# A change to a kernel

A Trainium2 kernel in Tile for eight cores. Each change is traced through the code before it is run; then its result is given, and at the end why.

## The inputs

From the reference program:

~~~python
D_MODEL = 1024
BATCH = 1
SEQ = 1024
DEPTH = 1
N_MIXERS = 3
CHUNK = 64
Q_BLOCK = 128
RMS_EPS = 1e-6
LN_EPS = 1e-5
CONV_WIDTH = D_MODEL
CONV_K = 31
FOX_HEAD_DIM = 64
FOX_HEADS = D_MODEL // FOX_HEAD_DIM
FOX_WIDTH = FOX_HEADS * FOX_HEAD_DIM
SSM_WIDTH = D_MODEL
SSM_GROUP = 16
SSM_GROUPS = SSM_WIDTH // SSM_GROUP
SSM_STATE = 64
DT_MIN = 1e-3
DT_MAX = 1e-1
N_CONV_LAYERS = len(range(0, DEPTH, N_MIXERS))
N_FOX_LAYERS = len(range(1, DEPTH, N_MIXERS))
N_SSM_LAYERS = len(range(2, DEPTH, N_MIXERS))
kernel_name = "interleaved_conv_fox_s5_trunk"
~~~

The reference program's inputs, by name, type and shape, before any split over the cores:

~~~text
x: bfloat16 [1, 1024, 1024]
norm_g: bfloat16 [1, 1024]
a_w_in: bfloat16 [1, 1024, 3072]
a_conv_w: bfloat16 [1, 31, 1024]
a_conv_b: bfloat16 [1, 1024]
a_ln_g: bfloat16 [1, 1024]
a_ln_b: bfloat16 [1, 1024]
a_w_out: bfloat16 [1, 1024, 1024]
b_w_in: bfloat16 [0, 1024, 4112]
b_f_bias: bfloat16 [0, 16]
b_q_norm: bfloat16 [0, 64]
b_k_norm: bfloat16 [0, 64]
b_w_out: bfloat16 [0, 1024, 1024]
c_w_in: bfloat16 [0, 1024, 2048]
c_log_dt: bfloat16 [0, 64]
c_a_re: bfloat16 [0, 64, 64]
c_a_im: bfloat16 [0, 64, 64]
c_b_re: bfloat16 [0, 64, 64, 16]
c_b_im: bfloat16 [0, 64, 64, 16]
c_c_re: bfloat16 [0, 64, 16, 64]
c_c_im: bfloat16 [0, 64, 16, 64]
c_d: bfloat16 [0, 1024]
c_w_glu: bfloat16 [0, 1024, 1024]
c_b_glu: bfloat16 [0, 1024]
c_w_out: bfloat16 [0, 1024, 1024]
~~~

## The kernel

This version passes the check below.

~~~python
from contextlib import ExitStack
import numpy as np
import ml_dtypes
import concourse.bass as bass
from concourse import mybir
from concourse.masks import make_identity
from concourse.libnrt import PhysicalAddress, logical_to_physical_core_id, get_dma_mask_from_physical
BF = mybir.dt.bfloat16
F32 = mybir.dt.float32
ACTF = mybir.ActivationFunctionType
ALU = mybir.AluOpType
ET = mybir.EngineType
SYNC_CLASS = mybir.DependencyClass.Sync
SYNC_REASON = mybir.DependencyReason.DATA
GROUP = [list(range(8))]
AXES = ("core_a", "core_b", "hbm")
D = 1024
KT = 8
TAPS = 31
PIECES = ((0,), (1,), (2,), (3,), (4,), (5,), (6,), (7,))
ND = 5
NT = 4 * TAPS
DEPTH = 6
QUARTERS = (0, 2, 1, 3)
PARTS = (64, 32, 32)
RMS_EPS = 1e-6
LN_EPS = 1e-5
def input_shard_spec():
    return {
        "a_conv_w": (None, None, AXES),
        "a_conv_b": (None, AXES),
    }
def const_table():
    sel = np.zeros((128, 2, 8 * ND), np.float32)
    for g in range(4):
        for tap in range(TAPS):
            for half in range(2):
                j = 30 - tap + g + 4 * half
                if j < 8 * ND:
                    sel[g * TAPS + tap, half, j] = 1.0
    chan = np.zeros((128, 16), np.float32)
    chan[np.arange(128), np.arange(128) % 16] = 1.0
    grp = np.zeros((128, 4), np.float32)
    for g in range(4):
        grp[g * TAPS:(g + 1) * TAPS, g] = 1.0
    rep = np.zeros((128, 128), np.float32)
    for g in range(4):
        rep[np.arange(TAPS), g * TAPS + np.arange(TAPS)] = 1.0
    pad = np.zeros((128, 256 - 148 - 16 * ND), np.float32)
    return np.concatenate([sel.reshape(128, -1), chan, grp, rep, pad], axis=1).astype(ml_dtypes.bfloat16)
def peers(arm):
    node = arm.node_id_4
    me = arm.logical % 8
    base = arm.logical - me
    src = logical_to_physical_core_id(arm.logical, node)
    res = []
    for r in range(8):
        d = logical_to_physical_core_id(base + r, node)
        res.append((PhysicalAddress.from_phys(d, node_id=node), get_dma_mask_from_physical(src, d)))
    return me, res
def near_far(res):
    near = [r for r in range(1, 8) if res[r][1] == 0xffff]
    return near, [r for r in range(1, 8) if r not in near]
def runs(ranks):
    spans = []
    for r in ranks:
        if spans and spans[-1][1] == r:
            spans[-1][1] = r + 1
        else:
            spans.append([r, r + 1])
    return spans
def kernel(tc, ins, outs):
    nc = tc.nc
    out = outs[0][0].rearrange("(s h) k -> s h k", h=8)
    x = ins["x"][0].rearrange("(s h) k -> h s k", h=8)
    w_in = ins["a_w_in"][0].rearrange("(kt k) n -> k kt n", k=128)
    w_out2 = ins["a_w_out"][0].rearrange("(b p h) n -> h p b n", p=128, h=2)
    w_out4 = ins["a_w_out"][0].rearrange("(b p h) n -> h p b n", p=128, h=4)
    PSUM = bass.MemoryType.PSUM
    ctab = nc.inline_tensor(const_table(), name="ctab")
    V, S, P, T = nc.vector, nc.scalar, nc.gpsimd, nc.tensor
    sync = nc.sync
    with ExitStack() as stack:
        p = stack.enter_context(tc.tile_pool(name="s", bufs=1))
        ps = stack.enter_context(tc.tile_pool(name="ps", bufs=1, space=PSUM))
        stack.enter_context(tc.manual_schedule(engines={ET.PE, ET.Activation, ET.DVE, ET.SP, ET.Pool}))
        def bank(i, name, shape, dt=F32):
            return ps.tile(shape, dt, tag=f"b{i}", name=name)
        def sb(name, shape, dt=BF):
            return p.tile(shape, dt, name=name)
        xo = sb("xo", [128, D])
        wab = [sb(f"wab{i}", [128, n, 2, 128]) for i, n in enumerate((4, 2, 2))]
        ws = [sb(f"ws{kt}", [128, 4, 2, 32]) for kt in range(KT)]
        wg = [sb(f"wg{i}", [128, D]) for i in range(KT)]
        wo = sb("wo", [128, 8, D])
        ct = sb("ct", [128, 256])
        par = sb("par", [8, 128])
        cw = sb("cw", [128, 128])
        grow = sb("grow", [128, D + 128])
        gall = sb("gall", [128, D + 128])
        cbias = gall[:, 0:128]
        lng = gall[:, 128:]
        lnb = sb("lnb", [128, D])
        row0 = sb("row0", [128, 128])
        V.memset(cw[:], 0.0)
        V.memset(lnb[:], 0.0)
        identf = sb("identf", [128, 128], F32)
        make_identity(nc, identf[:])
        ident = sb("ident", [128, 128])
        V.tensor_copy(ident[:], identf[:])
        ident = ident[:]
        V.memset(grow[:], 0.0)
        V.memset(row0[:], 0.0)
        V.memset(row0[0:1, :], 1.0)
        for arm in tc.SwitchCoreId([ET.SP], n=128):
            me = arm.logical % 8
            for i in range(2):
                sync.dma_start(out=xo[:, 512 * i:512 * i + 512], in_=x[me, :, 512 * i:512 * i + 512])
            for i, (k0, k1) in enumerate(((0, 4), (4, 6), (6, 8))):
                for a in range(2):
                    if (i, a) == (0, 1):
                        sync.dma_start(out=par[:], in_=ins["norm_g"][0].rearrange("(r c) -> r c", r=8))
                    sync.dma_start(out=wab[i][:, :, a, :], in_=w_in[:, k0:k1, a * D + me * 128:a * D + me * 128 + 128])
                if i == 0:
                    sync.dma_start(out=lnb[0:1, :], in_=ins["a_ln_b"][0:1, :])
                    sync.dma_start(out=ct[:], in_=ctab[:, :])
            rows = grow[:].rearrange("(q p) n -> q p n", p=32)[:, 0]
            sync.dma_start(out=rows[:, 0:128], in_=ins["a_conv_b"][0:1, :].broadcast_to([4, 128]))
            sync.dma_start(out=rows[:, 128:], in_=ins["a_ln_g"][0:1, :].broadcast_to([4, D]))
        S.preload_act_table_set("sigmoid_and_others")
        sel = ct[:, 0:16 * ND].rearrange("p (h j) -> p h j", h=2)
        chan = ct[:, 16 * ND:16 + 16 * ND]
        rep = ct[:, 20 + 16 * ND:148 + 16 * ND]
        hn = [sb(f"hn{i}", [128, 8, len(q), 128]) for i, q in enumerate(PIECES)]
        rall = sb("rall", [128, 8, 1], F32)
        recv = [sb(f"recv{i}", [128, 8, n]) for i, n in enumerate(PARTS)]
        G = sb("G", [128, 8, D])
        cc = stack.enter_context(tc.collective(replica_groups=GROUP, shared_outs=[t[:] for t in hn + recv + [rall, G]], sems=20))
        P.dma_start(out=cw[0:TAPS, :], in_=ins["a_conv_w"][0])
        mhalf = sb("mhalf", [128, 1], F32)
        V.memset(mhalf[:], -0.5)
        uT = [sb(f"uT{o}", [128, 2, 132]) for o in range(4)]
        for o in range(4):
            V.memset(uT[o][:, :, 0:4], 0.0)
        bd = sb("bd", [128, KT, 12, 16])
        V.memset(bd[:, :, 0:4, :], 0.0)
        V.memset(bd[:, :, 8:12, :], 0.0)
        def cols_of(ap, m):
            if m < 4:
                return ap.rearrange("k (b p h) -> k h b p", p=128, h=2)[:, 0, m]
            return ap.rearrange("k (b p h) -> k h b p", p=128, h=4)[:, 1 if m < 6 else 3, m % 2]
        warm = bank(7, "warm", [128, 1, 128])
        def warm_up(n, dst=warm):
            for _ in range(n):
                T.matmul(dst[:, 0, :], lhsT=ident, rhs=ident, start=True, stop=True)
        warm_up(13)
        hnp = [sb(f"hno{i}", [128, n, 128]) for i, n in enumerate((1, 1, 2, 2, 2))]
        hno = [hnp[0][:, 0], hnp[1][:, 0]] + [hnp[kt // 2 + 1][:, kt % 2] for kt in range(2, 8)]
        xT = [bank(t, f"xT{i}", [128, n, 128], BF) for i, (t, n) in enumerate(((0, 1), (1, 1), (2, 2), (3, 2), (5, 2)))]
        for kt in range(KT):
            T.transpose(xT[kt if kt < 2 else kt // 2 + 1][:, 0 if kt < 2 else kt % 2, :], xo[:, kt * 128:(kt + 1) * 128], ident)
            if kt == 3:
                warm_up(1)
        for i in range(5):
            (V.tensor_copy if i % 2 else S.copy)(hnp[i][:], xT[i][:])
        def all_gather(i):
            inc = cc.remote_dma_broadcast_einops(
                hn[i][:].rearrange("k r t s -> k r (t s)"), hno[i],
                remote_sem=cc.sems[i], repeat="R P F -> S P R F")
            cc.wait_inc(cc.sems[i], inc, acquire=[hn[i][:]])
        for i in range(5):
            all_gather(i)
        parT = bank(6, "parT", [128, 8], BF)
        T.transpose(parT[:], par[:], ident[0:8, 0:8])
        prm = sb("prm", [128, 8], F32)
        V.tensor_copy(prm[:], parT[:])
        nt = [bank(4 + i, f"nt{i}", [128, 2, 128]) for i in range(2)]
        def ln_bias(ms):
            for m in ms:
                i = T.matmul(nt[m // 2][:, m % 2, :], lhsT=cols_of(lnb[:], m), rhs=row0[:], start=(m % 2 == 0), stop=False, skip_group_check=True)
            return i
        warm_up(6)
        ln_bias(range(4))
        ss = sb("ss", [128, 2], F32)
        sq = sb("sq", [128, D])
        def scale_w(kt):
            src = wab[max(kt // 2 - 1, 0)][:, kt if kt < 4 else kt % 2].rearrange("k a (j o) -> k o a j", o=4)
            if kt in (0, 3):
                V.tensor_scalar(out=ws[kt][:], in0=src, scalar1=prm[:, kt:kt + 1], scalar2=None, op0=ALU.mult)
            else:
                S.activation(out=ws[kt][:], in_=src, func=ACTF.Copy, scale=prm[:, kt:kt + 1])
        z = [bank(i, f"z{i}", [128, 8, 64]) for i in range(4)]
        def in_proj(i, os=range(4), phs=range(8)):
            for t, kt in enumerate(PIECES[i]):
                for o in os:
                    for ph in phs:
                        T.matmul(z[o][:, ph], lhsT=hn[i][:, ph, t, :], rhs=ws[kt][:, o].rearrange("k a j -> k (a j)"),
                                 start=(kt == 0 and ph == 0), stop=(kt == 7), skip_group_check=True)
        cwp = bank(6, "cwp", [128, 128])
        cw4 = sb("cw4", [128, 128])
        for kt in range(4):
            scale_w(kt)
        V.scalar_tensor_tensor(out=sq[:, 512:], in0=xo[:, 512:], scalar=1.0 / D, in1=xo[:, 512:], op0=ALU.mult, op1=ALU.mult,
                               accum_out=ss[:, 1:2])
        in_proj(0, range(1))
        T.matmul(cwp[:], lhsT=rep, rhs=cw[:], start=True, stop=True)
        in_proj(0, range(1, 4))
        S.copy(cw4[0:NT, :], cwp[0:NT, :])
        grp = sb("grp", [128, 4], F32)
        V.tensor_copy(grp[:], ct[:, 16 + 16 * ND:20 + 16 * ND])
        for g in range(4):
            V.tensor_scalar(out=bd[0:NT, :, 4 + g, :].rearrange("p (o b) c -> p o b c", b=2),
                            in0=cw4[0:NT, :].rearrange("p (c b o) -> p o b c", b=2, o=4),
                            scalar1=grp[0:NT, g:g + 1], scalar2=None, op0=ALU.mult)
        S.activation(out=sq[:, 0:512], in_=xo[:, 0:512], func=ACTF.Square, scale=D ** -0.5, accum_out=ss[:, 0:1])
        rs = sb("rs", [128, 1], F32)
        V.tensor_scalar(out=rs[:], in0=ss[:, 0:1], scalar1=ss[:, 1:2], scalar2=RMS_EPS, op0=ALU.add, op1=ALU.add)
        rr = sb("rr", [128, 1], F32)
        P.tensor_tensor(out=rr[:], in0=rs[:], in1=mhalf[:], op=ALU.pow)
        inc = cc.remote_dma_broadcast_einops(rall[:].rearrange("p r o -> p r o"), rr[:], remote_sem=cc.sems[8], repeat="R P F -> S P R F")
        cc.wait_inc(cc.sems[8], inc, acquire=[rall[:]])
        rb = sb("rb", [128, 1])
        V.tensor_copy(rb[:], rr[:])
        for i in range(5, 8):
            all_gather(i)
        in_proj(1)
        tps = bank(6, "tps", [128, KT, 8 * ND])
        for b in range(KT):
            for half in range(2):
                T.matmul(tps[:, b, :], lhsT=bd[0:NT, b, 4 - 4 * half:12 - 4 * half].rearrange("p g c -> p (g c)"),
                         rhs=sel[0:NT, half, :], start=(b + half == 0), stop=(half == 1), skip_group_check=True)
        toep = sb("toep", [128, KT * ND, 8])
        V.tensor_copy(toep[:].rearrange("p a b -> p (a b)"), tps[:].rearrange("p a b -> p (a b)"))
        hg = sb("hg", [128, KT, 128])
        def scale_own(kt):
            S.activation(out=hg[:, kt, :], in_=hno[kt], func=ACTF.Copy, scale=prm[:, kt:kt + 1])
        for kt in range(5):
            scale_own(kt)
        scale_w(4)
        scale_w(5)
        in_proj(2)
        rqp = bank(7, "rqp", [128, 128])
        T.matmul(rqp[:], lhsT=rb[:].broadcast_to([128, 128]), rhs=ident, start=True, stop=True)
        rqb = sb("rqb", [128, 128])
        S.copy(rqb[:], rqp[:])
        scale_w(6)
        scale_w(7)
        for kt in range(5, 8):
            scale_own(kt)
        for i in range(3, 5):
            in_proj(i)
        W = [sb(f"W{o}", [128, 2 * ND, 16, 8]) for o in range(4)]
        gx = [sb(f"gx{i}", [128, 2, 128]) for i in range(4)]
        def build(eng, o, i0=0, i1=2 * ND):
            eng.tensor_tensor(out=W[o][:, i0:i1], in0=toep[:, 10 * o + i0:10 * o + i1, None, :].broadcast_to([128, i1 - i0, 16, 8]),
                              in1=chan[:, None, :, None].broadcast_to([128, i1 - i0, 16, 8]), op=ALU.mult)
        def gate_rows(i):
            V.tensor_tensor(out=gx[i][:], in0=hg[:, 2 * i:2 * i + 2, :], in1=rqb[:, None, :].broadcast_to([128, 2, 128]), op=ALU.mult)
        build(V, 0, 0, ND)
        for t in [wg[i // 2][:, 512 * (i % 2):512 * (i % 2) + 1] for i in range(DEPTH)]:
            V.tensor_copy(t, W[0][:, 0, 0, 0:1])
        build(V, 0, ND)
        for o in QUARTERS[1:]:
            build(P, o)
        for i in range(2):
            gate_rows(i)
        V.stream_shuffle(gall[:].bitcast(F32), grow[:].bitcast(F32), [0] * 32)
        for i in range(2, 4):
            gate_rows(i)
        chain = []
        def load(**kw):
            i = sync.dma_start(**kw)
            if len(chain) >= DEPTH:
                tc.add_manual_dep(i.ins, chain[-DEPTH].ins.name, mybir.DependencyInfo(SYNC_CLASS, SYNC_REASON), reason="few loads in flight")
            chain.append(i)
        def load_gate(i, h):
            load(out=wg[i][:, 512 * h:512 * h + 512], in_=w_in[:, i, 2 * D + 512 * h:2 * D + 512 * h + 512])
        for i in range(2 * KT - 1):
            load_gate(i // 2, i % 2)
        zr = [sb(f"zr{o}", [128, 8, 64]) for o in range(4)]
        th = [sb(f"th{o}", [128, 8, 32]) for o in range(4)]
        u = [sb(f"u{o}", [128, 8, 32]) for o in range(4)]
        send = [sb(f"send{i}", [128, 8, n]) for i, n in enumerate(PARTS)]
        sgT = [sb(f"sgT{i}", [128, 2, 128]) for i in range(4)]
        st = sb("st", [128, 3, 6], F32)
        mv = sb("mv", [128, 2], F32)
        y = [sb(f"y{n}", [128, 256]) for n in range(4)]
        def send_cols(i):
            inc = cc.remote_dma_broadcast_einops(recv[i][:], send[i][:], remote_sem=cc.sems[9 + i], rearrange="R P S F -> S P R F")
            cc.wait_inc(cc.sems[9 + i], inc, acquire=[recv[i][:]])
        zg = {0: bank(6, "zg0", [128, 2, 128]), 2: bank(7, "zg2", [128, 2, 128])}
        first = (0, 4, 6)
        def gate(kt, ms):
            for m in ms:
                T.matmul(zg7[:] if m == 7 else zg[m // 2][:, m % 2, :], lhsT=cols_of(wg[kt][:], m), rhs=gx[kt // 2][:, kt % 2],
                         start=(kt == 0 and (m % 2 == 0 or m == 7)), stop=(kt == KT - 1), skip_group_check=True)
        def gate_silu(i):
            S.activation(out=sgT[i][:], in_=zg[i][:], func=ACTF.Silu)
        def z_scale(o):
            V.tensor_tensor(out=zr[o][:], in0=z[o][:], in1=rall[:].broadcast_to([128, 8, 64]), op=ALU.mult)
        def sigmoid(o):
            S.activation(out=th[o][:], in_=zr[o][:, :, 32:], func=ACTF.Sigmoid)
        def glu(o):
            V.tensor_tensor(out=u[o][:], in0=th[o][:], in1=zr[o][:, :, 0:32], op=ALU.mult)
        cvp = [None] * 4
        def u_transpose(o):
            cvp[o] = bank(o, f"cv{o}", [128, 4, 128])
            pt = cvp[o][:, 2:4]
            for b in range(2):
                T.matmul(pt[:, b, :], lhsT=u[o][:].rearrange("p h (c b) -> p (h c) b", b=2)[:, :, b], rhs=ident,
                         start=(b == 0), stop=True, skip_group_check=True)
        def u_copy(o):
            S.copy(uT[o][:, :, 4:], cvp[o][:, 2:4])
        cv = [None] * 4
        def conv(o, bs=range(2)):
            cv[o] = cvp[o][:, 0:2].rearrange("p b (c h) -> p b c h", h=8)
            for b in bs:
                for d in range(ND):
                    h = 6 if d == ND - 1 else 8
                    i = T.matmul(cv[o][:, b, :, 0:h], lhsT=uT[o][:, b, 4 - d:132 - d], rhs=W[o][:, b * ND + d, :, 0:h],
                                 start=(b == 0 and d == 0), stop=(d == ND - 1), skip_group_check=True)
            return i
        def conv_out(o):
            if o % 2 == 0:
                dst = send[0][:].rearrange("p h (c b t) -> p t h c b", b=2, t=2)[:, o // 2]
            else:
                dst = send[1 + o // 2][:].rearrange("p h (c b) -> p h c b", b=2)
            return V.tensor_tensor(out=dst, in0=cv[o].rearrange("p b c h -> p h c b"),
                            in1=cbias.rearrange("p (c b o) -> p o c b", b=2, o=4)[:, o, None].broadcast_to([128, 8, 16, 2]), op=ALU.add)
        a, b, c, d = QUARTERS
        def last_pieces(o, ks=(5, 6, 7)):
            for i in ks:
                in_proj(i, [o])
        last_pieces(a, (5, 6))
        last_pieces(b, (5,))
        in_proj(6, [b], range(6))
        last_pieces(a, (7,))
        z_scale(a)
        sigmoid(a)
        in_proj(6, [b], range(6, 8))
        last_pieces(b, (7,))
        z_scale(b)
        sigmoid(b)
        glu(a)
        last_pieces(c)
        z_scale(c)
        glu(b)
        last_pieces(d)
        z_scale(d)
        u_transpose(a)
        u_copy(a)
        sigmoid(c)
        gate(0, (0, 1, 4, 5))
        gate(1, (0, 1, 4))
        u_transpose(b)
        u_copy(b)
        sigmoid(d)
        conv(a)
        glu(c)
        gate(2, (0,))
        u_transpose(c)
        u_copy(c)
        glu(d)
        conv_out(a)
        behind = conv(b)
        conv_out(b)
        send_cols(0)
        u_transpose(d)
        u_copy(d)
        conv(c)
        conv_out(c)
        send_cols(1)
        mark = conv(d)
        conv_out(d)
        send_cols(2)
        S.preload_act_table_set("silu_and_others")
        nt += [bank(2, "nt2", [128, 2, 128]), bank(1, "nt3", [128, 2, 128])]
        ln_bias(range(4, 8))
        chain[-DEPTH] = behind
        load_gate(KT - 1, 1)
        chain[-DEPTH] = mark
        late = []
        for n in range(4):
            cols = slice(n * 256, (n + 1) * 256)
            for m, src in ((0, w_out2[0, :, 0:2]), (2, w_out2[0, :, 2:4]), (4, w_out4[1]), (6, w_out4[3])):
                kw = dict(out=wo[:, m:m + 2, cols], in_=src[:, :, cols])
                if n == 3 and m > 0:
                    late.append(kw)
                else:
                    load(**kw)
        zg[1] = bank(0, "zg1", [128, 2, 128])
        zg[3] = bank(3, "zg3", [128, 2, 128])
        zg7 = None
        gate(2, (1,))
        for kt in range(3, KT):
            gate(kt, (0, 1))
        gate_silu(0)
        zg7 = bank(6, "zg7", [128, 128])
        for kt in range(KT - 1):
            gate(kt, (2, 3))
        gate(1, (5,))
        for kt in range(2, 5):
            gate(kt, (4, 5))
        gate(KT - 1, (2, 3))
        gate_silu(1)
        for kt in range(5, KT):
            gate(kt, (4, 5))
        gate_silu(2)
        for kt in range(4):
            gate(kt, (6,))
        for i in range(3):
            V.bn_stats(st[:, i, :], recv[i][:].rearrange("p r c -> p (r c)"))
            if i == 1:
                V.tensor_scalar(out=st[:, 0, 2:3], in0=st[:, 0, 2:3], scalar1=D * LN_EPS, scalar2=None, op0=ALU.add)
        V.bn_aggr(mv[:], st[:].rearrange("p a b -> p (a b)"))
        lr = sb("lr", [128, 1], F32)
        P.tensor_tensor(out=lr[:], in0=mv[:, 1:2], in1=mhalf[:], op=ALU.pow)
        for t in [hno[7][0:1, 0:1]] + [t[0:1, 0, 0:1] for t in send]:
            P.memset(t, 0.0)
        xg = [sb(f"xg{i}", [128, 8 * n]) for i, n in enumerate(PARTS)]
        dl = sb("dl", [128, 128])
        sv = [sb(f"sv{i}", [128, 2, 128]) for i in range(4)]
        vT = [sb(f"vT{i}", [128, 2, 128]) for i in range(4)]
        yp = [[bank(0, "yp0a", [128, 128]), bank(7, "yp0b", [128, 128])]] + [[bank(b, f"yp{n}", [128, 256])] for n, b in ((1, 4), (2, 5), (3, 2))]
        gains = [lng.rearrange("p (i h) -> p h i", h=h)[:, o] for h, o in ((2, 0), (4, 1), (4, 3))]
        def out_proj(n, ms):
            w = 256 // len(yp[n])
            for m in ms:
                for i, t in enumerate(yp[n]):
                    c = slice(n * 256 + i * w, n * 256 + i * w + w)
                    if m >= 0:
                        mm = T.matmul(t[:], lhsT=vT[m // 2][:, m % 2, :], rhs=wo[:, m, c], start=(m == 0 and i == 0), stop=(m == 7))
                    elif i > 0:
                        T.matmul(t[:], lhsT=ident, rhs=xo[:, c], start=True, stop=False)
            return mm
        for i in range(3):
            rows = recv[i][:].rearrange("p r c -> p (r c)")
            V.scalar_tensor_tensor(out=xg[i][:], in0=rows, scalar=mv[:, 0:1], in1=gains[i], op0=ALU.subtract, op1=ALU.mult)
            if i == 0:
                V.tensor_scalar(out=dl[:], in0=ident, scalar1=lr[:], scalar2=None, op0=ALU.mult)
            for b in range(PARTS[i] // 16):
                m = first[i] + b
                T.matmul(nt[m // 2][:, m % 2, :], lhsT=xg[i][:, 128 * b:128 * b + 128], rhs=dl[:], start=False, stop=True, skip_group_check=True)
            for kt in ((4, 5, 6, 7), (0, 1), range(2, 8))[i]:
                gate(kt, (6,) if i == 0 else (7,))
        def silu_mul(j):
            S.activation(out=sv[j][:], in_=nt[j][:], func=ACTF.Silu)
            if j < 3:
                V.tensor_tensor(out=vT[j][:], in0=sv[j][:], in1=sgT[j][:], op=ALU.mult)
            else:
                for i, t in enumerate((zg[3][:, 0], zg7[:])):
                    S.activation(out=sgT[j][:, i], in_=t, func=ACTF.Silu)
                    V.tensor_tensor(out=vT[j][:, i], in0=sv[j][:, i], in1=sgT[j][:, i], op=ALU.mult)
        for j in range(4):
            silu_mul(j)
        for n in range(4):
            if n == 0:
                release = out_proj(0, range(-1, 6))
                out_proj(0, range(6, 8))
            else:
                out_proj(n, range(8))
            for i, t in enumerate(yp[n]):
                w = 256 // len(yp[n])
                dst = y[n][:, i * w:i * w + w]
                e = S.copy(dst, t[:]) if i else V.tensor_tensor(out=dst, in0=t[:], in1=xo[:, n * 256:n * 256 + w], op=ALU.add)
            if n == 0:
                for arm in tc.SwitchCoreId([ET.SP], n=128):
                    for kw, before in zip(late, chain[-DEPTH:]):
                        i = sync.dma_start(**kw)
                        after = before if arm.logical % 8 == 0 else release
                        tc.add_manual_dep(i.ins, after.ins.name, mybir.DependencyInfo(SYNC_CLASS, SYNC_REASON), reason="few loads in flight, then after the first quarter")
        for arm in tc.SwitchCoreId([ET.Pool], n=128):
            me, res = peers(arm)
            dst, mask = res[0]
            near, far = near_far(res)
            for n in range(4):
                if me != 0:
                    cc.remote_dma(G[:, me, n * 256:(n + 1) * 256], y[n][:], remote_sem=cc.sems[(12 if mask == 0xffff else 16) + n],
                                  pid=dst.pnc, routing_id=dst.rid, dma_engine_mask=mask)
                else:
                    for grp_, sem in ((near, 12), (far, 16)):
                        cc.wait_inc(cc.sems[sem + n], sum(bin(res[r][1]).count("1") for r in grp_),
                                    acquire=[G[:, r, n * 256:(n + 1) * 256] for r in grp_])
        for arm in tc.SwitchCoreId([ET.SP, ET.Activation], n=128):
            me, res = peers(arm)
            if me == 0:
                near, far = near_far(res)
                for n in range(2):
                    S.dma_start(out=out[:, 0, n * 256:(n + 1) * 256], in_=y[n][:])
                for kind, n in ((1, 0), (2, 0), (1, 1), (2, 1), (1, 2), (2, 2), (1, 3), (2, 3)):
                    cols = slice(n * 256, (n + 1) * 256)
                    if kind == 1 and n > 1:
                        sync.dma_start(out=out[:, 0, cols], in_=y[n][:])
                    for a, b in runs(near if kind == 1 else far):
                        sync.dma_start(out=out[:, a:b, cols], in_=G[:, a:b, cols])
~~~

## The check

Each version is built for the chip and then run in the instruction-level simulator with its race detector on. The run must end, and the outputs must be finite and agree with the reference within bounds. A version can fail by a data race, a semaphore race, a deadlock, NaN or inf, wrong values, a read of memory that it has not written, or a refusal by the build. The simulator fills memory that was never written with NaN and refuses most reads of bytes that still belong to an earlier tile. Tile gives a tile its slot at its first write; tiles of one tag take their slots in the order in which the code first writes them, while other ready work may be reordered; a deadlock over slots is found when the kernel is built.

## Change 1, to the kernel above

~~~diff
--- before.py
+++ after.py
@@ -142,9 +142,10 @@
         uT = [sb(f"uT{o}", [128, 2, 132]) for o in range(4)]
         for o in range(4):
             V.memset(uT[o][:, :, 0:4], 0.0)
-        bd = sb("bd", [128, KT, 12, 16])
-        V.memset(bd[:, :, 0:4, :], 0.0)
-        V.memset(bd[:, :, 8:12, :], 0.0)
+        bd = sb("bd", [128, KT, 4, 16])
+        toep = sb("toep", [128, KT * ND, 8])
+        taps = toep[:].rearrange("p (k d) h -> p k (d h)", d=ND)
+        V.memset(taps[64:, :, 0:4], 0.0)
         def cols_of(ap, m):
             if m < 4:
                 return ap.rearrange("k (b p h) -> k h b p", p=128, h=2)[:, 0, m]
@@ -175,12 +176,13 @@
         prm = sb("prm", [128, 8], F32)
         V.tensor_copy(prm[:], parT[:])
         nt = [bank(4 + i, f"nt{i}", [128, 2, 128]) for i in range(2)]
-        def ln_bias(ms):
-            for m in ms:
-                i = T.matmul(nt[m // 2][:, m % 2, :], lhsT=cols_of(lnb[:], m), rhs=row0[:], start=(m % 2 == 0), stop=False, skip_group_check=True)
-            return i
-        warm_up(6)
-        ln_bias(range(4))
+        warm_up(10)
+        bcp = bank(6, "bcp", [128, KT])
+        for m in range(KT):
+            T.matmul(bcp[:, m:m + 1], lhsT=cols_of(lnb[:], m), rhs=row0[:, 0:1], start=(m == 0), stop=True, skip_group_check=True)
+        bcol = sb("bcol", [128, KT], F32)
+        def ln_bias(i):
+            S.copy(nt[i][:], bcol[:, 2 * i:2 * i + 2, None].broadcast_to([128, 2, 128]))
         ss = sb("ss", [128, 2], F32)
         sq = sb("sq", [128, D])
         def scale_w(kt):
@@ -209,9 +211,10 @@
         grp = sb("grp", [128, 4], F32)
         V.tensor_copy(grp[:], ct[:, 16 + 16 * ND:20 + 16 * ND])
         for g in range(4):
-            V.tensor_scalar(out=bd[0:NT, :, 4 + g, :].rearrange("p (o b) c -> p o b c", b=2),
+            V.tensor_scalar(out=bd[0:NT, :, g, :].rearrange("p (o b) c -> p o b c", b=2),
                             in0=cw4[0:NT, :].rearrange("p (c b o) -> p o b c", b=2, o=4),
                             scalar1=grp[0:NT, g:g + 1], scalar2=None, op0=ALU.mult)
+        V.tensor_copy(bcol[:], bcp[:])
         S.activation(out=sq[:, 0:512], in_=xo[:, 0:512], func=ACTF.Square, scale=D ** -0.5, accum_out=ss[:, 0:1])
         rs = sb("rs", [128, 1], F32)
         V.tensor_scalar(out=rs[:], in0=ss[:, 0:1], scalar1=ss[:, 1:2], scalar2=RMS_EPS, op0=ALU.add, op1=ALU.add)
@@ -226,15 +229,15 @@
         in_proj(1)
         tps = bank(6, "tps", [128, KT, 8 * ND])
         for b in range(KT):
-            for half in range(2):
-                T.matmul(tps[:, b, :], lhsT=bd[0:NT, b, 4 - 4 * half:12 - 4 * half].rearrange("p g c -> p (g c)"),
-                         rhs=sel[0:NT, half, :], start=(b + half == 0), stop=(half == 1), skip_group_check=True)
-        toep = sb("toep", [128, KT * ND, 8])
-        V.tensor_copy(toep[:].rearrange("p a b -> p (a b)"), tps[:].rearrange("p a b -> p (a b)"))
+            T.matmul(tps[:, b, :], lhsT=bd[0:NT, b].rearrange("p g c -> p (g c)")[:, None, :].broadcast_to([NT, 2, 64]),
+                     rhs=sel[0:NT, 0, :], start=(b == 0), stop=True, skip_group_check=True)
+        V.tensor_copy(taps[0:64], tps[0:64])
         hg = sb("hg", [128, KT, 128])
         def scale_own(kt):
             S.activation(out=hg[:, kt, :], in_=hno[kt], func=ACTF.Copy, scale=prm[:, kt:kt + 1])
         for kt in range(5):
+            if kt == 3:
+                S.copy(taps[64:, :, 4:], tps[64:, :, 0:8 * ND - 4])
             scale_own(kt)
         scale_w(4)
         scale_w(5)
@@ -247,6 +250,8 @@
         scale_w(7)
         for kt in range(5, 8):
             scale_own(kt)
+        for i in range(2):
+            ln_bias(i)
         for i in range(3, 5):
             in_proj(i)
         W = [sb(f"W{o}", [128, 2 * ND, 16, 8]) for o in range(4)]
@@ -333,16 +338,17 @@
                 in_proj(i, [o])
         last_pieces(a, (5, 6))
         last_pieces(b, (5,))
-        in_proj(6, [b], range(6))
+        last_pieces(b, (6,))
+        in_proj(5, [c], range(3))
         last_pieces(a, (7,))
         z_scale(a)
         sigmoid(a)
-        in_proj(6, [b], range(6, 8))
         last_pieces(b, (7,))
         z_scale(b)
         sigmoid(b)
         glu(a)
-        last_pieces(c)
+        in_proj(5, [c], range(3, 8))
+        last_pieces(c, (6, 7))
         z_scale(c)
         glu(b)
         last_pieces(d)
@@ -351,7 +357,8 @@
         u_copy(a)
         sigmoid(c)
         gate(0, (0, 1, 4, 5))
-        gate(1, (0, 1, 4))
+        gate(1, (0, 1, 4, 5))
+        gate(2, (1,))
         u_transpose(b)
         u_copy(b)
         sigmoid(d)
@@ -375,7 +382,8 @@
         send_cols(2)
         S.preload_act_table_set("silu_and_others")
         nt += [bank(2, "nt2", [128, 2, 128]), bank(1, "nt3", [128, 2, 128])]
-        ln_bias(range(4, 8))
+        ln_bias(2)
+        ln_bias(3)
         chain[-DEPTH] = behind
         load_gate(KT - 1, 1)
         chain[-DEPTH] = mark
@@ -391,14 +399,12 @@
         zg[1] = bank(0, "zg1", [128, 2, 128])
         zg[3] = bank(3, "zg3", [128, 2, 128])
         zg7 = None
-        gate(2, (1,))
         for kt in range(3, KT):
             gate(kt, (0, 1))
         gate_silu(0)
         zg7 = bank(6, "zg7", [128, 128])
         for kt in range(KT - 1):
             gate(kt, (2, 3))
-        gate(1, (5,))
         for kt in range(2, 5):
             gate(kt, (4, 5))
         gate(KT - 1, (2, 3))
@@ -406,8 +412,11 @@
         for kt in range(5, KT):
             gate(kt, (4, 5))
         gate_silu(2)
-        for kt in range(4):
+        for kt in range(KT):
             gate(kt, (6,))
+        S.activation(out=sgT[3][:, 0], in_=zg[3][:, 0], func=ACTF.Silu)
+        for kt in range(2):
+            gate(kt, (7,))
         for i in range(3):
             V.bn_stats(st[:, i, :], recv[i][:].rearrange("p r c -> p (r c)"))
             if i == 1:
@@ -438,21 +447,19 @@
             V.scalar_tensor_tensor(out=xg[i][:], in0=rows, scalar=mv[:, 0:1], in1=gains[i], op0=ALU.subtract, op1=ALU.mult)
             if i == 0:
                 V.tensor_scalar(out=dl[:], in0=ident, scalar1=lr[:], scalar2=None, op0=ALU.mult)
+            if i == 2:
+                for kt in (6, 7):
+                    gate(kt, (7,))
             for b in range(PARTS[i] // 16):
                 m = first[i] + b
                 T.matmul(nt[m // 2][:, m % 2, :], lhsT=xg[i][:, 128 * b:128 * b + 128], rhs=dl[:], start=False, stop=True, skip_group_check=True)
-            for kt in ((4, 5, 6, 7), (0, 1), range(2, 8))[i]:
-                gate(kt, (6,) if i == 0 else (7,))
-        def silu_mul(j):
+            for kt in ((2, 3), (4, 5), ())[i]:
+                gate(kt, (7,))
+        for j in range(4):
+            if j == 3:
+                S.activation(out=sgT[3][:, 1], in_=zg7[:], func=ACTF.Silu)
             S.activation(out=sv[j][:], in_=nt[j][:], func=ACTF.Silu)
-            if j < 3:
-                V.tensor_tensor(out=vT[j][:], in0=sv[j][:], in1=sgT[j][:], op=ALU.mult)
-            else:
-                for i, t in enumerate((zg[3][:, 0], zg7[:])):
-                    S.activation(out=sgT[j][:, i], in_=t, func=ACTF.Silu)
-                    V.tensor_tensor(out=vT[j][:, i], in0=sv[j][:, i], in1=sgT[j][:, i], op=ALU.mult)
-        for j in range(4):
-            silu_mul(j)
+            V.tensor_tensor(out=vT[j][:], in0=sv[j][:], in1=sgT[j][:], op=ALU.mult)
         for n in range(4):
             if n == 0:
                 release = out_proj(0, range(-1, 6))
~~~

### Trace

1. The hunks, in order.
 - h1: `bd` shrinks to [128, KT, 4, 16]. `toep` is declared earlier, with the view `taps` [128, 8, 40] and a V.memset of `taps[64:, :, 0:4]`.
 - h2: the matmul form of `ln_bias` goes. `warm_up(6)` becomes `warm_up(10)` (bank 7). New `bcp` [128, 8] fp32, tag `b6`, takes 8 matmuls. New `bcol` [128, 8] in SBUF. `ln_bias(i)` is now an `S.copy` into `nt[i]`.
 - h3: `bd` is written at group `g`; `V.tensor_copy(bcol[:], bcp[:])` is added after the `bd` loop.
 - h4: one matmul per `b` into `tps` (bank 6) with a repeated stationary operand; V copies partitions 0-63, S copies 64-127 shifted by 4.
 - h5: `ln_bias(0)` and `ln_bias(1)` after the `scale_own` calls.
 - h6: pieces of quarters b and c are interleaved differently on PE.
 - h7: `gate(1, (5,))` and `gate(2, (1,))` move earlier.
 - h8: `ln_bias(2)` and `ln_bias(3)` on banks 2 and 1.
 - h9-h11: the gate order for m = 6, 7 changes, and SiLU of `zg[3]` and `zg7` comes earlier.

2. Toeplitz table, h1 and h4. The old `half` 0 used data for groups 0-3 followed by zeros; `half` 1 used zeros followed by data. So outputs 0-63 used `sel[:, 0]` and outputs 64-127 used `sel[:, 1]`. `sel` half 1 has j = 30 - tap + g + 4, which is half 0 shifted by 4. The new stationary operand repeats 64 columns twice, 128 in all, and gives half 0 in both. S then writes `taps[64:, :, 4:]` from `tps[64:, :, 0:36]`. The largest j of half 0 is 30 + 3 = 33, so nothing falls off at 36. The first four columns come from the memset. `taps` covers 40 = ND*8 entries per k, as `tps` does, so all of `toep` is written before `build`. This hunk closes.

3. PSUM writes in h4: `start=(b == 0)` clears bank 6's bits once. Each later b writes its own 40 columns with the bit clear, so it overwrites. 8*40 = 320 fp32 fits the 512 of a bank. This closes.

4. Bank 6 in h2 and h3. `bank(i, ...)` uses tag `b{i}` in a pool with `bufs=1`, so the tag has one slot. The `b6` tiles in order of first write are `parT`, `bcp`, `cwp`, `tps`, `zg0`, `zg7`. `parT` is read by `V.tensor_copy(prm[:], parT[:])` before the `bcp` matmuls in the text, so `bcp` gets its slot.

5. Question: is `bcp` finished when `cwp` needs the slot? PE writes `cwp` at `T.matmul(cwp[:], lhsT=rep, rhs=cw[:], ...)`, right after `in_proj(0, range(1))`. The only reader of `bcp` is `V.tensor_copy(bcol[:], bcp[:])`, which stands after the loop `for g in range(4): V.tensor_scalar(out=bd[0:NT, :, g, :]...)`. So the slot is released to `cwp` only after that V copy.

6. What stands before the V copy on V? The four `bd` instructions, g = 0 to 3, each with `in0=cw4[0:NT, :]`. `cw4` is written by `S.copy(cw4[0:NT, :], cwp[0:NT, :])`, which reads the `cwp` that PE writes. The dependences are:
 - the `cwp` matmul waits for the release of `bcp`;
 - that release waits for the `bcol` copy on V;
 - on V, the `bcol` copy stands behind the `bd` writes;
 - the `bd` writes wait for `cw4`, which waits for the `cwp` matmul.
 In written order these close a cycle.

7. Could the `bcol` copy move ahead of the `bd` writes? Its data needs only the eight `bcp` matmuls, so a reordering scheduler could place it first. The kernel, however, opens `tc.manual_schedule(engines={ET.PE, ET.Activation, ET.DVE, ET.SP, ET.Pool})`, which names DVE along with every other compute engine, so V is taken in the order written. The code around it fits that: every other reuse of a bank has the old tile's last read above the new tile's first write. `parT` is read before `cwp` in the old text, `zg[0]` is read by `gate_silu(0)` before `zg7`, and `nt[2]` is read before `yp3`. `bcp` is the one tile whose read falls below the next tile's write and also depends on it. The body of `manual_schedule` is not printed, so some doubt remains. With written order the cycle is certain, and the build finds it.

8. The seed in `nt`, h2, h5 and h8, in case the build got through. The Trainium skill on PSUM states that ScalarE writes neither set nor clear the written-bits, and that a matmul without the first-matmul flag overwrites where the bit is clear. The later matmul is `T.matmul(nt[m // 2]..., start=False, ...)`.
 - `nt[2]` and `nt[3]`, banks 2 and 1: `conv` set the bits of columns 0-255 on all 128 partitions (its d = 0 matmul covers 16*8 = 128 columns for each b). The later product adds to the seed there.
 - `nt[1]`, bank 5: the only earlier PE writes are the bf16 transposes of the last `xT`. By that page a 2-byte transpose clears the bank's bits and sets none on its own outputs. The product would replace the bias.
 - `nt[0]`, bank 4: no earlier PE write in this kernel; the old `start=(m % 2 == 0)` matmul is gone, and `warm_up(10)` goes to bank 7. Its bits are whatever was there before.
 So the bias of channels m = 2, 3, and perhaps 0, 1, may be lost. Whether that shows depends on the values of `a_ln_b`, which are not printed. This is a second fault, met later.

9. `bcol` values: `row0` has partition 0 set to one and the rest zero, so `bcp[:, m]` is row 0 of the `lnb` columns for m. `start` only at m = 0 leaves the other columns' bits clear, so they are overwritten. Correct.

10. h6: quarter c now gets piece 5 for ph 0-2, then ph 3-7, then pieces 6 and 7. Quarter b gets all of piece 6 before piece 7. All eight ph of every piece occur once, and `stop` stays at kt = 7, before `z_scale`. This closes.

11. Gate counts. m = 0: kt 0, 1, 2, 3-7. m = 1: 0, 1, 2, 3-7. m = 5: 0, 1, 2-4, 5-7. m = 6: all eight in one loop. m = 7: 0-1, 2-3 (i = 0), 4-5 (i = 1), 6-7 (i = 2). Each kt occurs once. `start` falls on kt = 0 with m even, or m = 7 in its own bank, and every SiLU read follows kt = 7 of its columns. `zg[3][:, 0]` is read after `gate(7, (6,))`, and m = 7 goes to `zg7` in bank 6, so there is no bank clash. This closes.

12. Ranking. The `b6` cycle among the `cwp` matmul, `cw4`, `bd` and the `bcol` copy is met first, at build, and needs nothing about input values. The lost seed in bank 5 would come later, as wrong values. The forecast is a deadlock over the single slot of `b6`; the remaining doubt is whether the V copy may be hoisted despite the manual schedule.

Verdict before the run: it deadlocks (chance of passing: 10 in 100).

### Result

The version was refused by the build.

~~~text
AssertionError: matmul: the stationary operand (lhsT) lowers to [[512, 124], [0, 2], [1, 64]], which must be a [K, M] pattern with exactly one free dimension (got 3 dims including the partition dim); slice or rearrange lhsT so its free dims merge (the compiler back end: "RHS AP can only have one free dimension")
~~~

## Trying a fix

The build refuses the stationary operand of the `tps` matmul. In [[512, 124], [0, 2], [1, 64]], 512 = 8*4*16 is the row of the shrunken `bd`, 124 is NT, and [0, 2] is the repeat from `broadcast_to([NT, 2, 64])`, which change 1 added. A step of 0 cannot merge with [1, 64], so two free dimensions remain. One repair is 128 adjacent stored columns: `bd` with eight groups, the upper four copied from the lower four, keeps one matmul per `b`. The `rb` broadcast has one free dimension and is sound. Two separate faults from the trace are mended too. By steps 5 to 7 `bcol` must be copied before `cwp` takes `b6`. By step 8 banks 4 and 5 need PE writes that set the bits of `nt[0]` and `nt[1]` before their seeds.

~~~diff
--- before.py
+++ after.py
@@ -143,5 +143,5 @@
         for o in range(4):
             V.memset(uT[o][:, :, 0:4], 0.0)
-        bd = sb("bd", [128, KT, 4, 16])
+        bd = sb("bd", [128, KT, 8, 16])
         toep = sb("toep", [128, KT * ND, 8])
         taps = toep[:].rearrange("p (k d) h -> p k (d h)", d=ND)
@@ -178,8 +178,11 @@
         nt = [bank(4 + i, f"nt{i}", [128, 2, 128]) for i in range(2)]
         warm_up(10)
+        for t in nt:
+            T.matmul(t[:], lhsT=ident, rhs=ident[:, None, :].broadcast_to([128, 2, 128]), start=True, stop=True)
         bcp = bank(6, "bcp", [128, KT])
         for m in range(KT):
             T.matmul(bcp[:, m:m + 1], lhsT=cols_of(lnb[:], m), rhs=row0[:, 0:1], start=(m == 0), stop=True, skip_group_check=True)
         bcol = sb("bcol", [128, KT], F32)
+        V.tensor_copy(bcol[:], bcp[:])
         def ln_bias(i):
             S.copy(nt[i][:], bcol[:, 2 * i:2 * i + 2, None].broadcast_to([128, 2, 128]))
@@ -215,5 +218,5 @@
                             in0=cw4[0:NT, :].rearrange("p (c b o) -> p o b c", b=2, o=4),
                             scalar1=grp[0:NT, g:g + 1], scalar2=None, op0=ALU.mult)
-        V.tensor_copy(bcol[:], bcp[:])
+        V.tensor_copy(bd[0:NT, :, 4:8, :], bd[0:NT, :, 0:4, :])
         S.activation(out=sq[:, 0:512], in_=xo[:, 0:512], func=ACTF.Square, scale=D ** -0.5, accum_out=ss[:, 0:1])
         rs = sb("rs", [128, 1], F32)
@@ -230,5 +233,5 @@
         tps = bank(6, "tps", [128, KT, 8 * ND])
         for b in range(KT):
-            T.matmul(tps[:, b, :], lhsT=bd[0:NT, b].rearrange("p g c -> p (g c)")[:, None, :].broadcast_to([NT, 2, 64]),
+            T.matmul(tps[:, b, :], lhsT=bd[0:NT, b].rearrange("p g c -> p (g c)"),
                      rhs=sel[0:NT, 0, :], start=(b == 0), stop=True, skip_group_check=True)
         V.tensor_copy(taps[0:64], tps[0:64])
~~~

The operand becomes [[1024, 124], [1, 128]], one free dimension, with both halves equal. The early `bcol` copy needs only `bcp`, so `b6` has no cycle. One matmul of 256 columns sets every bit of each seeded tile, `S.copy` then replaces the data, and the later products add to it. The new copy costs 1 KiB more per partition for `bd`. The main risks are that space and the unprinted rules for accumulating onto a ScalarE seed. Chance of passing: 77 in 100.

The patched version passed the check.

The run confirms that an operand with one free dimension is accepted and that the whole passes. That cures the fault and keeps one matmul per `b`, at the price of one more V copy and a `bd` of eight groups against change 1's four (the passing kernel had twelve). The early `bcol` copy and the two seeding matmuls were not tested alone, so neither second fault is proven by a run. The patched version was not run on a chip.

## Why change 1 failed

The rule that decides the case comes from the message: a matmul's stationary operand must be a [K, M] pattern whose free dimensions merge into one. The removed operand, `bd[0:NT, b, 4 - 4 * half:12 - 4 * half]` flattened, was a slice of 8*16 = 128 adjacent elements. The zero groups stored around the data, and a second matmul per `b`, let it stay one run.

On a chip. The build refuses this version, so no program exists and nothing reaches a chip.

The trace in hindsight. Step 2 went wrong. It said the new stationary operand "repeats 64 columns twice, 128 in all" and closed the hunk on values alone. That the operand is legal for a matmul was assumed, and step 3 looked only at the output side. By contrast `rb[:].broadcast_to([128, 128])`, in the kernel that passes, is a single step-0 dimension.

The cycle of steps 5 to 7 follows if V keeps the written order, which step 7 inferred from `manual_schedule`, whose body is not printed. No run reported it: the operand was refused first. So step 7's "the build finds it" was not borne out, and step 12's ranking of the cycle as met first, with its forecast of a deadlock, was wrong. The patched version takes the `bcol` copy above the first write of `cwp`, so it was built without that cycle. Step 8's lost seed was not run either. The patched version sets the bits of `nt[0]` and `nt[1]` with PE writes before the seeds, and its pass does not show whether the check would have failed without them.

To carry over. When a change gives a matmul a new stationary operand, by a repeat or by any other view, write out its step and count pairs: a zero-step pair beside a contiguous run does not merge, and this build accepts only one free dimension there.
